# A change to a kernel

A Trainium2 kernel in raw Bass. Each change is traced through the code before it is run; then its result is given, and at the end why.

## The inputs

From the reference program:

~~~python
D_MODEL = 1024
BATCH = 1
SEQ = 256
DEPTH = 1
DEC_BATCH = 1
DEC_SEQ = 512
PAST_LEN = 128
GRID_W = 64
N_Q_HEADS = 8
N_KV_HEADS = 2
HEAD_DIM = 64
ATTN_W = N_Q_HEADS * HEAD_DIM
KV_W = N_KV_HEADS * HEAD_DIM
ROPE_THETA = 10000.0
Q_BLOCK = 128
SSD_HEADS = 8
SSD_HEAD_DIM = 64
D_INNER = SSD_HEADS * SSD_HEAD_DIM
SSD_GROUPS = 2
D_STATE = 128
D_CONV = 5
CHUNK = 128
CONV_CH = D_INNER + 2 * SSD_GROUPS * D_STATE
MIX_W = ATTN_W + D_INNER
_K0 = ATTN_W
_V0 = _K0 + KV_W
_Z0 = _V0 + KV_W
_XBC0 = _Z0 + D_INNER
_DT0 = _XBC0 + CONV_CH
IN_COLS = _DT0 + 2 * SSD_HEADS
N_EXPERTS = 16
CAPACITY_FACTOR = 2
D_EXPERT = 1024
PLE_DIM = 256
DN_ALPHA = (2.0 * DEPTH) ** 0.25
DN_BETA = (8.0 * DEPTH) ** -0.25
NORM_EPS = 1e-6
LN_EPS = 1e-5
kernel_name = "hymba_gqa_ssd_expert_choice_encoder"
~~~

The reference program's inputs, by name, type and shape:

~~~text
x_prompt: float32 [1, 256, 1024]
x_sample: float32 [1, 512, 1024]
p_prompt: float32 [1, 1, 256, 256]
p_sample: float32 [1, 1, 512, 256]
ln_in_g: float32 [1024]
ln_in_b: float32 [1024]
w_in: float32 [1, 1024, 2320]
q_norm_w: float32 [1, 64]
k_norm_w: float32 [1, 64]
conv_w: float32 [1, 5, 1024]
conv_b: float32 [1, 1024]
dt_bias: float32 [1, 2, 8]
a_log: float32 [1, 2, 8]
d_skip: float32 [1, 8]
ssd_norm_w: float32 [1, 512]
w_out: float32 [1, 1024, 1024]
ln1_g: float32 [1, 1024]
ln1_b: float32 [1, 1024]
w_router: float32 [1, 1024, 16]
w_e_gate: float32 [1, 16, 1024, 1024]
w_e_up: float32 [1, 16, 1024, 1024]
w_e_down: float32 [1, 16, 1024, 1024]
w_ple_gate: float32 [1, 1024, 1024]
b_ple_gate: float32 [1, 1024]
w_ple: float32 [1, 256, 1024]
ln2_g: float32 [1, 1024]
ln2_b: float32 [1, 1024]
~~~

## The kernel

This version passes the check below. Parts that the changes do not touch are left out, as marked.

~~~python
from contextlib import ExitStack
import numpy as np
import concourse.bass as bass
from concourse import mybir
ALU = mybir.AluOpType
ACT = mybir.ActivationFunctionType
F32 = mybir.dt.float32
F32R = mybir.dt.float32r
BF16 = mybir.dt.bfloat16
U32 = mybir.dt.uint32
I32 = mybir.dt.int32
X = mybir.AxisListType.X
P = 128
D = 1024
KD = D // P
HD = 64
NQ, NKV = 8, 2
NH = 8
GROUPS, HPG = 2, 4
NSTATE = 128
TAPS = 5
CONV = 1024
KC = CONV // P
NE = 16
PLE = 256
GRID_W = 64
THETA = 10000.0
NORM_EPS, LN_EPS = 1e-6, 1e-5
ALPHA = 2.0 ** 0.25
K0, V0, Z0, XBC0, DT0, IN_COLS = 512, 640, 768, 1280, 2304, 2320
NB = 6
NEG = -1e30
def shape_constants(lengths):
    i = np.arange(P)
    ident = np.eye(P)
    upto = (i[:, None] <= i[None, :]) * 1.0
    onward = (i[:, None] >= i[None, :]) * 1.0
    mask_f = np.where(upto > 0, 0.0, NEG)
    mask_b = np.where(onward > 0, 0.0, NEG)
    inv = THETA ** (-np.arange(HD // 4) / (HD // 4))
    cs = []
    for n in lengths:
        pos = np.stack([np.arange(n) // GRID_W, np.arange(n) % GRID_W], -1)
        ang = (pos[:, :, None] * inv).reshape(n // P, P, HD // 2)
        cs.append(np.stack([np.cos(ang), np.sin(ang)], 2))
    cs = np.concatenate(cs).transpose(1, 0, 2, 3).reshape(P, -1)
    return np.concatenate([ident, upto, onward, mask_f, mask_b, cs], 1).astype(np.float32)
def hymba_layer(nc, A, consts, out_prompt, out_sample):
    TP = A["x_prompt"].shape[1] // P
    TS = A["x_sample"].shape[1] // P
    NT = TP + TS
    T = NT * P
    SEQS = [(0, TP), (TP, TS)]
    CAPP, CAPS = TP * P * 2 // NE, TS * P * 2 // NE
    CAP = CAPP + CAPS
    PADW = TP * P + TS * P + 6
    CW = PADW - 4
    def conv_col(t):
        return t * P if t < TP else t * P + 2
    ctx = ExitStack()
    with ctx:
        def sb(name, shape, dt=F32):
            return ctx.enter_context(nc.sbuf_tensor(name, shape, dt))
        def sem(name):
            return ctx.enter_context(nc.semaphore(name))
        at = {}
        def sb_at(name, shape):
            t = sb(name, shape)
            at[name] = nc.sbuf_base - 4 * int(np.prod(shape[1:]))
            return t
        def over(name, base, skip, shape):
            return nc.alloc_sbuf_tensor_at(name, shape, F32R, offset=at[base] + 4 * skip).ap()
        ring = sb_at("ring", [P, 3, KD * 512])
        late = sb_at("late", [P, KC * (PADW + CW)])
        xa = sb_at("xa", [P, NT, D])
        xT = sb_at("xT", [P, KD, T])
        mix = sb_at("mix", [P, NT, D])
        kvd = sb("kvd", [P, NT, 272])
        cst = sb("cst", [P, 5 * P + NT * 64])
        gb_in = sb_at("gb_in", [P, 2, D])
        gB, bB = sb("gB", [P, D]), sb("bB", [P, D])
        ssdw = sb("ssdw", [P, 512])
        qkw = sb("qkw", [P, 2, HD])
        hpar = sb("hpar", [P, 3, 16])
        maskb = sb("maskb", [P, 2, P], BF16)
        identb = sb("identb", [P, P], BF16)
        ones = sb("ones", [P, P])
        wr = sb("wr", [P, KD, NE])
        cw = sb("cw", [P, KC, TAPS + 1])
        stats = sb("stats", [P, 2, 12])
        mv = sb("mv", [P, NT, 2])
        sd = sb("sd", [P, 2, NT])
        qks = sb("qks", [P, 2, 3, 10])
        dtw = sb("dtw", [P, 9, NT * 16])
        att = sb("att", [P, 3, NT * NQ])
        gss = sb("gss", [P, 3, NT * GROUPS])
        rt = sb("rt", [P, 1, NT * NE])
        rs6 = sb("rs6", [P, 3, NT])
        topv = sb("topv", [NE, CAP])
        topi = sb("topi", [NE, CAP], U32)
        gateT = sb("gateT", [CAP, NE])
        idxT = sb("idxT", [CAP, NE], I32)
        idx_now = sb("idx_now", [CAP, 2], I32)
        qksq = sb("qksq", [P, 640])
        ps = ctx.enter_context(nc.psum_tensor("ps", [P, 8, 512], F32))
        x1_rows = nc.dram_tensor("x1_rows", (T, D), F32, kind="Internal").ap()
        acc_rows = nc.dram_tensor("acc_rows", (T, D), F32, kind="Internal").ap()
        ident = cst[:, 0:P]
        topf = cst[0:NE, 3 * P:3 * P + CAP]
        upto, onward = cst[:, P:2 * P], cst[:, 2 * P:3 * P]
        masks = cst[:, 3 * P:5 * P]
        rope = cst[:, 5 * P:].rearrange("p (t c a f) -> p t c a f", t=NT, c=2, a=2)
        u_pad = late[:, 0:KC * PADW].rearrange("p (m c) -> p m c", m=KC)
        conv = late[:, KC * PADW:].rearrange("p (m c) -> p m c", m=KC)
        cw_rows = late[0:TAPS + 1, KC * PADW + 6 * CW:KC * PADW + 6 * CW + CONV]
        xtok = late[:, 0:NT * 512].rearrange("p (t c) -> p t c", t=NT)
        btok = late[:, NT * 512:NT * 768].rearrange("p (t c) -> p t c", t=NT)
        slot = [ring[:, j, :] for j in range(3)] + [late[:, j * 4096:(j + 1) * 4096] for j in range(3)]
# ... lines 119 to 124 left out
        NPREV = sum(n - 1 for _, n in SEQS)
        state = s0[:, 0:4 * NPREV * 256].rearrange("p (d g n c) -> p d g n c", d=2, g=2, n=NPREV)
        prob = s1[:, 0:2048].rearrange("p (b c) -> p b c", b=4)
        dec = s1[:, 2048:3072].rearrange("p (d h l) -> p d h l", d=2, h=HPG)
        msum = s1[:, 3072:3584].rearrange("p (h l) -> p h l", h=HPG)
        offm = s1[:, 3584:4096].rearrange("p (d c) -> p d c", d=2)
        xrows = late[:, KC * PADW:KC * PADW + 4 * CW]
        tri_r = over("tri_r", "late", NT * 768, [P, 2, P])
        a_r = [over(f"a_r{i}", "late", NT * 768 + 2 * P + i * NT * 16, [P, NT, 16]) for i in range(2)]
        probT = [xrows[:, 0:2048].rearrange("p (b c) -> p b c", b=4),
                 gb_in[:, :, :].rearrange("p a c -> p (a c)").rearrange("p (b c) -> p b c", b=4)]
        cbT = xrows[:, 2048:2176]
        yadd = xrows[:, 2176:2432]
        ysum = xrows[:, 2432:2688]
        ysq = xrows[:, 2688:2944]
        xsc = qksq[:, 0:512].rearrange("p (d c) -> p d c", d=2)
        rot = gb_in[:, 0, 0:512].rearrange("p (b c) -> p b c", b=2)
        mixf = mix[:, :, :].rearrange("p t c -> p (t c)")
        sig = mixf[:, 4 * D:5 * D].rearrange("p (b c) -> p b c", b=2)
        logitsT = gB[0:NE, 0:T]
        affw = [gB[0:NE, 0:T], bB[0:NE, 0:T]]
# ... lines 146 to 156 left out
        CH = 2 * D
        raw = [late[:, j * CH:(j + 1) * CH] for j in range(NB)]
        where = [("ring", 4), ("ring", 8), ("xT", 0), ("xT", 4), ("ring", 0), ("mix", 0)]
        high = [over(f"high{j}", b, o * D, [P, CH]) for j, (b, o) in enumerate(where)]
        where[3] = ("gb_in", -2)
# ... lines 162 to 172 left out
        s_prep = sem("s_prep")
# ... lines 174 to 193 left out
        s_cums = sem("s_cums")
# ... lines 195 to 209 left out
        s_edec = sem("s_edec")
# ... lines 211 to 214 left out
        s_cbs = sem("s_cbs")
# ... lines 216 to 273 left out
        COLS = {"q": (0, K0), "kv": (K0, 256), "z": (0, 512)}
        tr_units = [(s_xT, t + 1) for t in range(NT)] + [(s_cw, 1)] \
            + [(s_xB, t + 1) for t in range(NT)] + [(s_qkT, t + 1) for t in range(NT)]
        U_XB, U_QK = NT + 1, 2 * NT + 1
        att_units = [(t, 4 * i + j) for t in range(NT) for i in range(NKV) for j in range(4)]
        NU = len(att_units)
        NG = NU // 4
# ... lines 281 to 283 left out
        EARLY = 8
# ... lines 285 to 296 left out
        QC = D // (2 * P)
        FIRST, PER = 2 * QC, 3 * QC
        def buf(i):
            return i % NB
        def buf0(n):
            return (n + NB - FIRST % NB) % NB
        def seq(e, i):
            return PER * e + (FIRST - PER + i)
        def landed(e, i):
            before = [buf0(n) for n in range(FIRST)].count(buf(i))
            return 16 * (PER // NB) * (e - 1) + 16 * (before + 1 + i // NB)
        DT, ANEG, ACUM, NACUM, EA, WDEC, CD, W1, W2 = range(9)
        def d16(r):
            return dtw[:, r, :].rearrange("p (t c) -> p t c", t=NT)
        block = ctx.enter_context(nc.Block())
        class Chain:
            def __init__(self, eng, s):
                self.eng, self.s, self.n = eng, s, 0
            def step(self, ins):
                self.n += 1
                ins.then_inc(self.s, 1)
            def settle(self):
                self.eng.wait_ge(self.s, self.n)
            def link(self, ins):
                self.step(ins)
                self.settle()
        @block.sync
        def _(sp):
# ... lines 325 to 327 left out
            def xtile(name, i):
                return A[name][0][i * P:(i + 1) * P, :]
            def bc(ap):
                return ap.partition_broadcast(P)
            def load_x(t):
                src = xtile("x_prompt", t) if t < TP else xtile("x_sample", t - TP)
                sp.dma_start(xa[:, t, :], src).then_inc(s_xin[t], 16)
            load_x(0)
            sp.dma_start(cst[:, 0:P], consts[:, 0:P]).then_inc(s_const, 16)
            sp.dma_start(gA, bc(A["ln_in_g"])).then_inc(s_const, 16)
            sp.dma_start(bA, bc(A["ln_in_b"])).then_inc(s_const, 16)
# ... lines 339 to 343 left out
            sp.dma_start(wkv[:, :, 256:272],
                         win[:, :, DT0:IN_COLS]).then_inc(s_slot[1], 16)
            sp.dma_start(cst[:, P:], consts[:, P:]).then_inc(s_tab, 16)
            for t in range(3, NT):
                load_x(t)
# ... lines 349 to 364 left out
            def load_wout(j, h):
                c = slice(h * 512, (h + 1) * 512)
                for i in range(2):
                    rows = A["w_out"][0][i * 256:(i + 1) * 256, c].rearrange("(k p) c -> p k c", p=HD)
                    sp.dma_start(slotk[j][i * HD:(i + 1) * HD, 0:4, :], rows).then_inc(s_slot[j], 16)
                sp.dma_start(slotk[j][:, 4:8, :], wout[:, 4:8, c]).then_inc(s_slot[j], 16)
# ... lines 371 to 384 left out
            def load(j, w, e, q):
                sp.dma_start(raw[j].rearrange("p (k c) -> p k c", k=2),
                             w[e, :, 2 * q:2 * q + 2, :]).then_inc(s_raw[j], 16)
# ... lines 388 to 418 left out
            for s in s_acc:
                sp.wait_ge(s, 16 * NT)
        @block.gpsimd
        def _(pool):
            ch = Chain(pool, s_pool)
            nc.gpsimd.memset(ones[:], 1.0)
            for c0, w in ((0, 2), (2 + TP * P, 2), (4 + T, 2)):
                nc.gpsimd.memset(u_pad[:, :, c0:c0 + w], 0.0)
            pool.wait_ge(s_const, 16 * 3)
            pool.wait_ge(s_tab, 16)
            nc.gpsimd.tensor_copy(maskb[:], masks.rearrange("p (d l) -> p d l", d=2))
            nc.gpsimd.tensor_copy(identb[:], ident).then_inc(s_prep, 1)
            pool.wait_ge(s_xa, NT)
            for t in range(NT):
                pool.wait_ge(s_rr, t + 1)
                for src, h0, n, w in ((mix[:, t, 0:512], 0, NQ, 0), (kvd[:, t, 0:P], NQ, NKV, 1)):
                    v = src.rearrange("p (h c) -> p h c", c=HD)
                    rs = qks[:, t % 2, 2, h0:h0 + n].unsqueeze(2).broadcast_to([P, n, HD])
                    ch.link(nc.gpsimd.tensor_tensor(v, v, rs, ALU.mult))
                    wb = qkw[:, w, :].unsqueeze(1).broadcast_to([P, n, HD])
# ... lines 439 to 452 left out
                pool.wait_ge(s_rope, t + 1)
            pool.wait_ge(s_cums, 2)
            pool.wait_ge(s_xB, NT)
            for n, (d, t, g, i, first) in enumerate(upd):
# ... lines 457 to 463 left out
            pool.wait_ge(s_proj, len(groups))
            nc.gpsimd.memset(kz, 0.0).then_inc(s_kz, 1)
            def heads(ap):
                return ap.rearrange("p (h c) -> p h c", h=HPG)
            def normalise(u):
                L = seq_of[att_units[u][0]][1] * P
                pool.wait_ge(s_rc, u + 1)
                nc.gpsimd.tensor_scalar(prob[:, u % 4, 0:L], prob[:, u % 4, 0:L], att[:, 2, u:u + 1], None,
                                        ALU.mult).then_inc(s_pn, 1)
            def ssd_sums(n):
                t, g = ssd_units[n]
                pool.wait_ge(s_tfb, n + 1)
                if n:
                    pool.wait_ge(s_y, n)
                nc.gpsimd.tensor_tensor(msum, dec[:, 0], dec[:, 1], ALU.add).then_inc(s_m, 1)
                if n:
                    pool.wait_ge(s_yo, n)
# ... lines 481 to 489 left out
            def gate(n):
                t, g = ssd_units[n]
                pool.wait_ge(s_yo, n + 1)
                z = mix[:, t, 512 + g * 256:512 + (g + 1) * 256]
                nc.gpsimd.tensor_tensor(z, ysum, z, ALU.mult).then_inc(s_yz, 1)
            pool.wait_ge(s_param, 16 * 11)
            for i in range(NU + 1):
# ... lines 497 to 505 left out
            def gather():
                pool.indirect_dma_start(xe, None, x1_rows,
                                        bass.IndirectOffsetOnAxis(ap=idx_now[:, 0:1], axis=0)
                                        ).then_inc(s_gath, 16)
# ... lines 510 to 524 left out
            def scatter():
                pool.indirect_dma_start(acc_rows, bass.IndirectOffsetOnAxis(ap=idx_now[:, 1:2], axis=0),
                                        ye, None, compute_op=ALU.add).then_inc(s_scat, 16)
            def pick(col, e):
                return nc.gpsimd.tensor_copy(idx_now[:, col:col + 1], idxT[:, bass.ds(e, 1)])
# ... lines 530 to 548 left out
            for t in range(NT - 1):
                pool.wait_ge(s_ln_g, t + 1)
                nc.gpsimd.tensor_tensor(fin[:, t, :], fin[:, t, :], bB[:], ALU.add).then_inc(s_y2, 1)
        @block.scalar
        def _(act):
            ch = Chain(act, s_act)
            nvar = [0]
            def root():
                nvar[0] += 1
                act.wait_ge(s_var, nvar[0])
            def copy(o, i):
                return nc.scalar.activation(o, i, ACT.Copy)
            def x_std(t):
                root()
                nc.scalar.activation(sd[:, 0, t:t + 1], sd[:, 0, t:t + 1], ACT.Sqrt).then_inc(s_std, 1)
            def xT_out(t):
                act.wait_ge(s_tr, t + 1)
                b = 2 * (t % 2)
                for half in range(2):
                    last = copy(xT[:, 4 * half:4 * half + 4, t * P:(t + 1) * P],
                                ps[:, b + half, :].rearrange("p (k c) -> p k c", k=4))
                last.then_inc(s_xT, 1)
# ... lines 571 to 574 left out
            for g in groups:
# ... lines 576 to 579 left out
                if g[0] == "q":
                    copy(mix[:, g[1], 0:512].rearrange("p (j i c) -> p i j c", i=2, j=4),
                         bank.rearrange("p (i j c) -> p i j c", i=2, j=4)).then_inc(s_projo, 1)
                    if g[1] + 1 < NT:
                        xT_out(g[1] + 1)
                elif g[0] == "kv":
                    copy(kvd[:, g[1], :], bank[:, 0:272]).then_inc(s_projo, 1)
                elif g[0] == "xbc":
                    a, w = SEQS[g[2]]
                    c0 = 2 + a * P + 2 * g[2]
                    copy(u_pad[:, g[1], c0:c0 + w * P], bank[:, 0:w * P]).then_inc(s_projo, 1)
                    if g[2] == 1 and g[1] < NT:
                        root()
                        nc.scalar.activation(qks[:, g[1] % 2, 1, :], qks[:, g[1] % 2, 0, :],
                                             ACT.Sqrt).then_inc(s_std, 1)
                    if g[1:] == (NT, 1):
                        act.wait_ge(s_dt1, 1)
                        nc.scalar.activation(dtw[:, W1, :], dtw[:, W1, :], ACT.Exp)
                        nc.scalar.activation(hpar[:, 1, :], hpar[:, 1, :], ACT.Exp).then_inc(s_dt2, 1)
                        act.wait_ge(s_dt1, 2)
                        nc.scalar.activation(dtw[:, ACUM, :], dtw[:, W2, :], ACT.Ln).then_inc(s_dt2, 1)
                else:
                    if g[1] == 0:
                        for m in range(KC):
                            act.wait_ge(s_conv, m + 1)
                            nc.scalar.activation(conv[:, m, :], conv[:, m, :], ACT.Silu).then_inc(s_silu, 1)
                        act.wait_ge(s_proj, n + 1)
                    nc.scalar.activation(mix[:, g[1], 512:D], ps[:, 4 + n % 2, :], ACT.Silu).then_inc(s_projo, 1)
                    if g[1] == 0:
                        act.wait_ge(s_cums, 1)
                        nc.scalar.activation(dtw[:, EA, :], dtw[:, ACUM, :], ACT.Exp)
                        nc.scalar.activation(dtw[:, WDEC, :], dtw[:, W1, :], ACT.Exp)
                        nc.scalar.activation(dtw[:, CD, :], dtw[:, CD, :], ACT.Exp).then_inc(s_ecum, 1)
                    elif g[1] <= 3:
                        for t in (2 * g[1] - 2, 2 * g[1] - 1):
                            u = U_XB + t
                            act.wait_ge(s_tr, u + 1)
# ... lines 617 to 630 left out
            def probabilities(u):
                L = seq_of[att_units[u][0]][1] * P
                act.wait_ge(s_max, u + 1)
                if u >= 4:
                    act.wait_ge(s_pt, u - 3)
                nc.scalar.activation(prob[:, u % 4, 0:L], ps[:, u % 3, 0:L], ACT.Exp,
                                     bias=att[:, 0, u:u + 1], scale=HD ** -0.5,
                                     accum_out=att[:, 1, u:u + 1]).then_inc(s_exp, 1)
            def decays(n, d):
                t, g = ssd_units[n]
                act.wait_ge(s_dec, n + 1)
                if n:
                    act.wait_ge(s_m, n)
                for h in range(HPG):
                    c = d * NH + g * HPG + h
                    last = nc.scalar.activation(dec[:, d, h], ps[:, 5 + d, h * P:(h + 1) * P],
                                                ACT.Exp, bias=d16(NACUM)[:, t, c:c + 1])
                last.then_inc(s_edec, 1)
            def squares(n):
                t, g = ssd_units[n]
                act.wait_ge(s_yz, n + 1)
                if n:
                    act.wait_ge(s_gs, n)
                nc.scalar.activation(ysq, mix[:, t, 512 + g * 256:512 + (g + 1) * 256], ACT.Square,
                                     accum_out=gss[:, 0, n:n + 1]).then_inc(s_gs, 1)
            def group_root(a, b):
                root()
                nc.scalar.activation(gss[:, 1, a:b], gss[:, 1, a:b], ACT.Sqrt).then_inc(s_std, 1)
            for i in range(NU + 1):
                if i < NU:
                    probabilities(i)
                if i % 2 == 0 and i:
                    u = i - 1
                    act.wait_ge(s_rc, u + 1)
                    v = prob[:, u % 4, 0:seq_of[att_units[u][0]][1] * P]
                    nc.scalar.activation(v, v, ACT.Copy, scale=att[:, 2, u:u + 1]).then_inc(s_pna, 1)
                if i < NU:
                    if i % 4 < 2:
# ... lines 669 to 675 left out
            def mix_turned(t):
                act.wait_ge(s_tr, 3 * NT + 1 + t + 1)
                copy(xT[:, 4:8, t * P:(t + 1) * P],
                     ps[:, t % 4, :].rearrange("p (k c) -> p k c", k=4)).then_inc(s_mixT, 1)
# ... lines 680 to 686 left out
            def sigmoid(u):
                act.wait_ge(s_pg, u + 1)
                if u >= 2:
                    act.wait_ge(s_acc[u % 2], 16 * (u // 2))
                nc.scalar.activation(sig[:, u % 2, :], ps[:, 2 * (u % 2), :], ACT.Sigmoid).then_inc(s_sig, 1)
# ... lines 692 to 706 left out
            act.wait_ge(s_lgd, 1)
            nc.scalar.activation(rt[:, 0, :], rt[:, 0, :], ACT.Exp).then_inc(s_lge, 1)
            def split(j, landings):
                act.wait_ge(s_raw[j], landings)
                copy(high[j], raw[j]).then_inc(s_high, 1)
            def split0(n):
                if n >= NB:
                    act.wait_ge(s_used, n - NB + 1)
                split(buf0(n), 16 * (n // NB + 1))
            def split_next(e, i):
                act.wait_ge(s_used, seq(e, i) - NB + 1)
                split(buf(i), landed(e, i))
            def high8(dst, done):
                for half in range(2):
                    last = copy(dst[0][:, 4 * half:4 * half + 4, :],
                                ps[:, 6 + half, 0:4 * CAP].rearrange("p (k c) -> p k c", k=4))
                last.then_inc(done, 1)
            def rows_high(e):
                act.wait_ge(s_xeT_p, e + 1)
                high8(xeT, s_xeT_h)
            def hid_high(e):
                act.wait_ge(s_hT_p, e + 1)
                high8(hidT, s_hT_h)
            def silu(e, first=False):
                act.wait_ge(s_used, (QC if first else seq(e, QC)))
                nc.scalar.activation(hid, ps[0:CAP, 0:2, :].rearrange("p b c -> p (b c)"),
                                     ACT.Silu).then_inc(s_hs, 1)
# ... lines 734 to 781 left out
            for t in range(NT):
# ... lines 783 to 785 left out
                nc.scalar.activation(fin[:, t, :], fin[:, t, :], ACT.Identity, bias=mv[:, t, 1:2],
                                     scale=sd[:, 1, t:t + 1]).then_inc(s_ln_z, 1)
        @block.vector
        def _(dve):
            ch = Chain(dve, s_dve)
            nroot = [0]
            def ln_stats(t, src, eps):
                for half in range(2):
                    ch.step(nc.vector.bn_stats(stats[:, t % 2, 6 * half:6 * half + 6],
                                               src[:, half * 512:(half + 1) * 512]))
                ch.settle()
                ch.link(nc.vector.bn_aggr(mv[:, t, :], stats[:, t % 2, :]))
                nc.vector.tensor_scalar(sd[:, 0, t:t + 1], mv[:, t, 1:2], eps, None, ALU.add).then_inc(s_var, 1)
            def ln_apply(t, x, o, g, b, done, landed=None):
                nroot[0] += 1
                dve.wait_ge(s_std, nroot[0])
                ch.link(nc.vector.reciprocal(sd[:, 1, t:t + 1], sd[:, 0, t:t + 1]))
                ch.link(nc.vector.tensor_scalar(o, x, mv[:, t, 0:1], sd[:, 1, t:t + 1], ALU.subtract, ALU.mult))
                if landed:
                    dve.wait_ge(*landed)
                ch.link(nc.vector.tensor_tensor(o, o, g[:], ALU.mult))
                nc.vector.tensor_tensor(o, o, b[:], ALU.add).then_inc(done, 1)
            for t in range(NT):
                dve.wait_ge(s_xin[t], 16)
# ... lines 810 to 816 left out
            def qk_rms(t):
# ... lines 818 to 826 left out
                nc.vector.tensor_scalar(qks[:, t % 2, 0, :], qks[:, t % 2, 0, :], 1.0 / HD, NORM_EPS, ALU.mult,
                                        ALU.add).then_inc(s_var, 1)
                nroot[0] += 1
                dve.wait_ge(s_std, nroot[0])
                nc.vector.reciprocal(qks[:, t % 2, 2, :], qks[:, t % 2, 1, :]).then_inc(s_rr, 1)
            def conv_tile(m):
                dve.wait_ge(s_projo, gidx["xbc", m, 1] + 1)
                ch.link(nc.vector.tensor_scalar(conv[:, m, :], u_pad[:, m, 0:CW], cw[:, m, 0:1],
                                                cw[:, m, TAPS:TAPS + 1], ALU.mult, ALU.add))
                for j in range(1, TAPS):
                    ins = nc.vector.scalar_tensor_tensor(conv[:, m, :], u_pad[:, m, j:j + CW], cw[:, m, j:j + 1],
                                                         conv[:, m, :], ALU.mult, ALU.add)
                    if j == TAPS - 1:
                        ins.then_inc(s_conv, 1)
                    else:
                        ch.link(ins)
            dve.wait_ge(s_param, 16 * 11)
            dve.wait_ge(s_prep, 1)
            def dt_first():
                raw = kvd[:, :, 256:272]
                ch.link(nc.vector.tensor_tensor(d16(DT), raw, hpar[:, 0, :].unsqueeze(1).broadcast_to([P, NT, 16]),
                                                ALU.add))
                nc.vector.scalar_tensor_tensor(dtw[:, W1, :], dtw[:, DT, :], -1.0, dtw[:, DT, :], ALU.mult,
                                               ALU.min).then_inc(s_dt1, 1)
                dve.wait_ge(s_dt2, 1)
                nc.vector.tensor_scalar(dtw[:, W2, :], dtw[:, W1, :], 1.0, None, ALU.add).then_inc(s_dt1, 1)
                dve.wait_ge(s_dt1, 2)
            for m in range(KC):
# ... lines 855 to 869 left out
                                           hpar[:, 1, :].unsqueeze(1).broadcast_to([P, NT, 16]), ALU.mult,
                                           ALU.mult).then_inc(s_a, 1)
            conv_tile(KC - 1)
            dve.wait_ge(s_tab, 16)
            dve.wait_ge(s_conv, KC)
            dve.wait_ge(s_a, 1)
            nc.vector.tensor_copy(tri_r, cst[:, P:3 * P].rearrange("p (d l) -> p d l", d=2))
            ch.link(nc.vector.tensor_copy(a_r[0], d16(ANEG)))
            nc.vector.tensor_tensor(a_r[1], d16(ANEG), a_r[0], ALU.subtract).then_inc(s_ar, 1)
            dve.wait_ge(s_cum, 1)
            cum = ps[:, 6, 0:NT * 16].rearrange("p (d t h) -> p t d h", d=2, h=NH)
            tot = ps[:, 7, 0:NT * 16]
            a4 = dtw[:, ACUM, :].rearrange("p (t d h) -> p t d h", d=2, h=NH)
            ch.step(nc.vector.tensor_copy(dtw[:, CD, :], tot))
            ch.link(nc.vector.tensor_copy(a4, cum))
            ch.step(nc.vector.tensor_scalar(dtw[:, NACUM, :], dtw[:, ACUM, :], -1.0, None, ALU.mult))
            nc.vector.tensor_tensor(dtw[:, W1, :], dtw[:, CD, :], dtw[:, ACUM, :], ALU.subtract).then_inc(s_cums, 1)
            dve.wait_ge(s_ecum, 1)
            nc.vector.tensor_tensor(dtw[:, WDEC, :], dtw[:, WDEC, :], dtw[:, DT, :], ALU.mult).then_inc(s_cums, 1)
            for n, (d, t, g, i, first) in enumerate(upd):
                dve.wait_ge(s_st, n + 1)
                new = state[:, d, g, i, :]
                prod = ps[:, 6 + n % 2, 0:256]
                if first:
                    nc.vector.tensor_copy(new, prod).then_inc(s_sts, 1)
                else:
# ... lines 896 to 899 left out
                    ch.link(nc.vector.tensor_tensor(o, old, w.unsqueeze(2).broadcast_to([P, HPG, HD]), ALU.mult))
                    nc.vector.tensor_tensor(new, new, prod, ALU.add).then_inc(s_sts, 1)
            def row_max(u):
                L = seq_of[att_units[u][0]][1] * P
                dve.wait_ge(s_sc, u + 1)
                ch.link(nc.vector.reduce_max(att[:, 2, u:u + 1], ps[:, u % 3, 0:L], X))
                nc.vector.tensor_scalar(att[:, 0, u:u + 1], att[:, 2, u:u + 1], -(HD ** -0.5), None,
                                        ALU.mult).then_inc(s_max, 1)
            def pt_out(u):
                n = seq_of[att_units[u][0]][1]
                dve.wait_ge(s_pt, u + 1)
                if u >= 8:
                    dve.wait_ge(s_pv, u // 4 - 1)
                nc.vector.tensor_copy(probT[u // 4 % 2][:, 0:n, (u % 4) * P:(u % 4 + 1) * P],
                                      ps[:, 3, 0:n * P].rearrange("p (b c) -> p b c", c=P)).then_inc(s_pts, 1)
            def att_out(G):
                t, i = G // NKV, G % NKV
                dve.wait_ge(s_pv, G + 1)
                nc.vector.tensor_copy(mix[i * HD:(i + 1) * HD, t, 0:512],
                                      ps[i * HD:(i + 1) * HD, 4, :]).then_inc(s_ao, 1)
            def weights(n):
                t, g = ssd_units[n]
                dve.wait_ge(s_cb, n + 1)
                if n:
                    dve.wait_ge(s_tfb, n)
                nc.vector.tensor_copy(cbT, ps[:, 7, 0:P]).then_inc(s_cbs, 1)
                dve.wait_ge(s_cbs, n + 1)
                dve.wait_ge(s_edec, 2 * n + 2)
                for d in range(2):
                    for h in range(HPG):
                        c = d * NH + g * HPG + h
                        v = dec[:, d, h]
                        last = nc.vector.scalar_tensor_tensor(v, v, d16(DT)[:, t, c:c + 1], cbT,
                                                              ALU.mult, ALU.mult)
                last.then_inc(s_tfb, 1)
                dve.wait_ge(s_off, n + 1)
                if n:
                    dve.wait_ge(s_t, n)
                for d in range(2):
                    if (d, t) in prev_at:
# ... lines 940 to 945 left out
            def y_out(n):
                dve.wait_ge(s_y, n + 1)
                dve.wait_ge(s_t, n + 1)
                if n:
                    dve.wait_ge(s_yz, n)
                nc.vector.tensor_tensor(ysum, yadd, ps[:, 7, 0:256], ALU.add).then_inc(s_yo, 1)
            def group_var(a, b):
                dve.wait_ge(s_gs, b)
                nc.vector.tensor_scalar(gss[:, 1, a:b], gss[:, 0, a:b], 1.0 / 256, NORM_EPS, ALU.mult,
                                        ALU.add).then_inc(s_var, 1)
            def group_scale(a, b):
                nroot[0] += 1
                dve.wait_ge(s_std, nroot[0])
                ch.link(nc.vector.reciprocal(gss[:, 2, a:b], gss[:, 1, a:b]))
            def group_norm(n):
                t, g = ssd_units[n]
                y = mix[:, t, 512 + g * 256:512 + (g + 1) * 256]
                nc.vector.scalar_tensor_tensor(y, y, gss[:, 2, n:n + 1], ssdw[:, g * 256:(g + 1) * 256],
                                               ALU.mult, ALU.mult).then_inc(s_ssd, 1)
# ... lines 965 to 989 left out
            for t in range(NT):
                dve.wait_ge(s_o, t + 1)
                b = 4 + 2 * (t % 2)
                nc.vector.scalar_tensor_tensor(xa[:, t, :], xa[:, t, :], ALPHA,
                                               ps[:, b:b + 2, :].rearrange("p b c -> p (b c)"),
                                               ALU.mult, ALU.add).then_inc(s_res, 1)
                dve.wait_ge(s_res, t + 1)
                ln_stats(t, xa[:, t, :], LN_EPS)
                ln_apply(t, xa[:, t, :], xa[:, t, :], gB, bB, s_x1)
            def base(u):
                h, t = ple_units[u]
                dve.wait_ge(s_sig, u + 1)
                b = sig[:, u % 2, :]
                ch.link(nc.vector.tensor_tensor(b, b, ps[:, 2 * (u % 2) + 1, :], ALU.mult))
                nc.vector.scalar_tensor_tensor(b, xa[:, t, h * 512:(h + 1) * 512], ALPHA, b, ALU.mult,
                                               ALU.add).then_inc(s_base, 1)
            base(0)
            base(1)
# ... lines 1008 to 1033 left out
            ch.link(nc.vector.tensor_copy(topf[:, CAPP:CAP], topi[:, CAPP:CAP]))
            nc.vector.tensor_scalar(topf[:, CAPP:CAP], topf[:, CAPP:CAP], float(TP * P), None, ALU.add).then_inc(s_top, 1)
            base(5)
            base(6)
            dve.wait_ge(s_topT, 1)
            nc.vector.tensor_copy(idxT[:], ps[0:CAP, 5, 0:NE]).then_inc(s_idx, 1)
            nc.vector.tensor_copy(gateT[:], ps[0:CAP, 5, NE:2 * NE]).then_inc(s_idx, 1)
            def split(j):
                nc.vector.tensor_tensor(low[j], raw[j], high[j], ALU.subtract).then_inc(s_low, 1)
            def split0(n):
                dve.wait_ge(s_high, n + 1)
                split(buf0(n))
            def split_next(e, i):
                dve.wait_ge(s_high, seq(e, i) + 1)
                split(buf(i))
# ... lines 1049 to 1052 left out
            def low8(dst, ready, n, done):
                dve.wait_ge(ready, n)
                for half in range(2):
                    k = slice(4 * half, 4 * half + 4)
                    last = nc.vector.tensor_tensor(
                        dst[1][:, k, :], ps[:, 6 + half, 0:4 * CAP].rearrange("p (k c) -> p k c", k=4),
                        dst[0][:, k, :], ALU.subtract)
                last.then_inc(done, 1)
            def rows_low(e):
                low8(xeT, s_xeT_h, e + 1, s_xeT)
            def hid_low(e):
                low8(hidT, s_hT_h, e + 1, s_hT)
            def hidden(e, first=False):
                dve.wait_ge(s_used, (2 * QC if first else seq(e, 2 * QC)))
                dve.wait_ge(s_hs, e + 1)
                nc.vector.tensor_tensor(hid, hid, ps[0:CAP, 2:4, :].rearrange("p b c -> p (b c)"),
                                        ALU.mult).then_inc(s_hid, 1)
            def ye_out(e, gate, first=False):
                if not first:
                    dve.wait_ge(s_scat, 16 * e)
                dve.wait_ge(s_used, seq(e + 2, 0) if not isinstance(e, int) or e < NE - 1 else seq(NE, QC))
                nc.vector.tensor_scalar(ye, ps[0:CAP, 4:6, :].rearrange("p b c -> p (b c)"), gate, None,
                                        ALU.mult).then_inc(s_ye, 1)
# ... lines 1076 to 1124 left out
            def last_stats(t):
                dve.wait_ge(s_fin[t], 16)
                ln_stats(t, fin[:, t, :], LN_EPS)
            def last_scalars(t):
                nroot[0] += 1
                dve.wait_ge(s_std, nroot[0])
                ch.link(nc.vector.reciprocal(sd[:, 1, t:t + 1], sd[:, 0, t:t + 1]))
                nc.vector.tensor_scalar(mv[:, t, 1:2], mv[:, t, 0:1], sd[:, 1, t:t + 1], -1.0, ALU.mult,
                                        ALU.mult).then_inc(s_ln_s, 1)
# ... lines 1134 to 1141 left out
            dve.wait_ge(s_ln_g, NT)
            nc.vector.tensor_tensor(fin[:, NT - 1, :], fin[:, NT - 1, :], bB[:], ALU.add).then_inc(s_y2_last, 1)
        @block.tensor
        def _(pe):
# ... lines 1146 to 1160 left out
            def eight(src):
                return [[(j * P, src[:, (4 * half + j) * P:(4 * half + j + 1) * P]) for j in range(4)]
                        for half in range(2)]
# ... lines 1164 to 1212 left out
            def cumulate():
                pe.wait_ge(s_a, 1)
                pe.wait_ge(s_projo, gidx["z", 0])
                pe.wait_ge(s_tab, 16)
                nc.tensor.matmul(ps[:, 6, 0:NT * NH], upto, an[:, :, 0:NH], start=True, stop=True)
                nc.tensor.matmul(ps[:, 6, NT * NH:2 * NT * NH], onward, an[:, :, NH:16], start=True, stop=True)
                pe.wait_ge(s_prep, 1)
                nc.tensor.matmul(ps[:, 7, 0:NT * 16], ones[:], dtw[:, ANEG, :], start=True,
                                 stop=True).then_inc(s_cum, 1)
            def x_token_major(t):
                c = conv_col(t)
                pe.wait_ge(s_silu, KC)
                unit([[(m * P, conv[:, m, c:c + P]) for m in range(4)],
                      [(m * P, conv[:, 4 + m, c:c + P]) for m in range(2)]])
            def chunk_state(n):
                d, t, g, i, first = upd[n]
                pe.wait_ge(s_ws, n + 1)
                pe.wait_ge(s_xB, NT)
                if n >= 2:
                    pe.wait_ge(s_sts, n - 1)
                else:
                    pe.wait_ge(s_cums, 1)
                nc.tensor.matmul(ps[:, 6 + n % 2, 0:256], btok[:, t, g * P:(g + 1) * P], xsc[:, n % 2, :],
                                 start=True, stop=True).then_inc(s_st, 1)
            pe.wait_ge(s_slot[1], 48)
            for t, g in enumerate(z_groups):
# ... lines 1239 to 1250 left out
            def scores(u):
                t, h = att_units[u]
                a, n = seq_of[t]
                if u >= 3:
                    pe.wait_ge(s_exp, u - 2)
                nc.tensor.matmul(ps[:, u % 3, 0:n * P], qT[:, h % 4, t * P:(t + 1) * P],
                                 kz[:, h // 4, a * P:(a + n) * P], start=True, stop=True).then_inc(s_sc, 1)
            def turn(u):
                n = seq_of[att_units[u][0]][1]
                if u % 2:
                    pe.wait_ge(s_pna, u // 2 + 1)
                else:
                    pe.wait_ge(s_pn, u // 2 + 1)
                if u:
                    pe.wait_ge(s_pts, u)
                for b in range(n):
                    last = nc.tensor.transpose(ps[:, 3, b * P:(b + 1) * P], prob[:, u % 4, b * P:(b + 1) * P], ident)
                last.then_inc(s_pt, 1)
            def pv(G):
                a, n = seq_of[G // NKV]
                pe.wait_ge(s_pts, 4 * G + 4)
                if G:
                    pe.wait_ge(s_ao, G)
                for b in range(n):
                    last = nc.tensor.matmul(ps[:, 4, :], kvd[:, a + b, P:2 * P], probT[G % 2][:, b, :],
                                            start=(b == 0), stop=(b == n - 1))
                last.then_inc(s_pv, 1)
            def decay(n):
                t, g = ssd_units[n]
                if n:
                    pe.wait_ge(s_offm, n)
                    pe.wait_ge(s_edec, 2 * n)
                for d in range(2):
                    bank = ps[:, 5 + d, :]
                    for h in range(HPG):
                        c = d * NH + g * HPG + h
                        nc.tensor.matmul(bank[:, h * P:(h + 1) * P], identb[:], maskb[:, d, :],
                                         start=True, stop=False)
                        for i in range(2):
                            last = nc.tensor.matmul(bank[:, h * P:(h + 1) * P],
                                                    a_r[i][:, t, c:c + 1].broadcast_to([P, P]), tri_r[:, d, :],
                                                    start=False, stop=(i == 1))
                last.then_inc(s_dec, 1)
            def cb(n):
                t, g = ssd_units[n]
                cc = conv_col(t)
                if n:
                    pe.wait_ge(s_yo, n)
                nc.tensor.matmul(ps[:, 7, 0:P], conv[:, 4 + g, cc:cc + P],
                                 conv[:, 6 + g, cc:cc + P], start=True, stop=True).then_inc(s_cb, 1)
            def before(n):
                t, g = ssd_units[n]
                cc = conv_col(t)
                pe.wait_ge(s_edec, 2 * n + 2)
                for d in range(2):
                    if (d, t) in prev_at:
                        last = nc.tensor.matmul(ps[:, 5, d * 256:(d + 1) * 256], conv[:, 6 + g, cc:cc + P],
                                                state[:, d, g, prev_at[d, t], :], start=True, stop=True)
                last.then_inc(s_off, 1)
            def y(n):
                t, g = ssd_units[n]
                pe.wait_ge(s_m, n + 1)
                for h in range(HPG):
                    last = nc.tensor.matmul(ps[:, 7, h * HD:(h + 1) * HD], msum[:, h],
                                            xtok[:, t, (g * HPG + h) * HD:(g * HPG + h + 1) * HD],
                                            start=True, stop=True)
                last.then_inc(s_y, 1)
# ... lines 1318 to 1339 left out
            def mix_turn(t):
                pe.wait_ge(s_ssd, 2 * t + 2)
                if t >= 4:
                    pe.wait_ge(s_mixT, t - 3)
                for j in range(4):
                    last = nc.tensor.transpose(ps[:, t % 4, j * P:(j + 1) * P],
                                               mix[:, t, 512 + j * P:512 + (j + 1) * P], ident)
                last.then_inc(s_tr, 1)
# ... lines 1348 to 1361 left out
            def x1_turn(t):
                pe.wait_ge(s_x1, t + 1)
                if t < 2:
                    pe.wait_ge(s_pT, 1)
                else:
                    pe.wait_ge(s_x1T, t - 1)
                b = 2 * (t % 2)
                for j in range(KD):
                    last = nc.tensor.transpose(ps[:, b + j // 4, (j % 4) * P:(j % 4 + 1) * P],
                                               xa[:, t, j * P:(j + 1) * P], ident)
                last.then_inc(s_tr, 1)
# ... lines 1373 to 1441 left out
            nc.tensor.transpose(ps[0:CAP, 5, 0:NE], topf[:], ident[0:NE, 0:NE])
            nc.tensor.transpose(ps[0:CAP, 5, NE:2 * NE], topv[:], ident[0:NE, 0:NE]).then_inc(s_topT, 1)
            for u in range(6, 2 * NT - 1):
                ple_unit(u)
            def turn8(src, done):
                for j in range(KD):
                    last = nc.tensor.transpose(ps[:, 6 + j // 4, (j % 4) * CAP:(j % 4 + 1) * CAP],
                                               src[:, j * P:(j + 1) * P], ident[0:CAP, 0:CAP])
                last.then_inc(done, 1)
            def rows_turn(e):
                pe.wait_ge(s_gath, 16 * (e + 1))
                turn8(xe, s_xeT_p)
            def hid_turn(e):
                pe.wait_ge(s_hid, e + 1)
                turn8(hid, s_hT_p)
            def chunk(lhs, bank, q, j, n):
                pe.wait_ge(s_low, n + 1)
                for i in range(2):
                    k = 2 * q + i
                    for h in range(2):
                        c = slice(i * D + h * 512, i * D + (h + 1) * 512)
                        o = ps[0:CAP, bank + h, :]
                        nc.tensor.matmul(o, lhs[0][:, k, :], high[j][:, c], start=(k == 0), stop=False)
                        nc.tensor.matmul(o, lhs[0][:, k, :], low[j][:, c], start=False, stop=False)
                        last = nc.tensor.matmul(o, lhs[1][:, k, :], high[j][:, c], start=False,
                                                stop=(k == KD - 1))
                last.then_inc(s_used, 1)
            def gate(e):
                pe.wait_ge(s_xeT, e + 1)
                pe.wait_ge(s_hs, e)
                for q in range(QC):
                    chunk(xeT, 0, q, buf(q), seq(e, q))
            def up(e):
                pe.wait_ge(s_hid, e)
                for q in range(QC):
                    chunk(xeT, 2, q, buf(QC + q), seq(e, QC + q))
            def down(e, first=False, mid=None):
                pe.wait_ge(s_hT, e + 1)
                if not first:
                    pe.wait_ge(s_ye, e)
                for q in range(QC):
                    if q == QC // 2 and mid:
                        mid()
                    chunk(hidT, 4, q, buf(2 * QC + q), seq(e + 1, 2 * QC + q))
# ... lines 1486 to 1517 left out
NAMES = ["x_prompt", "x_sample", "p_prompt", "p_sample", "ln_in_g", "ln_in_b", "w_in", "q_norm_w",
# ... lines 1519 to 1521 left out
def kernel(**inputs):
# ... lines 1523 to 1526 left out
    for name in NAMES:
        a = np.ascontiguousarray(inputs[name])
        arrays[f"in_{name}"] = a
        A[name] = nc.dram_tensor(f"in_{name}", a.shape, mybir.dt.from_np(a.dtype), kind="ExternalInput").ap()
# ... lines 1531 to 1533 left out
    consts = nc.dram_tensor("shape_constants", c.shape, F32, kind="ExternalInput").ap()
    outs = [nc.dram_tensor(f"out_{i}", (1, n, D), F32, kind="ExternalOutput").ap()
# ... lines 1536 to 1540 left out
~~~

## The check

Each version is built for the chip and then run in the instruction-level simulator with its race detector on. The run must end, and the outputs must be finite and agree with the reference within bounds. A version can fail by a data race, a semaphore race, a deadlock, NaN or inf, wrong values, a read of memory that it has not written, or a refusal by the build. The simulator fills memory that was never written with NaN and refuses most reads of bytes that still belong to an earlier tile.

## Change 1, to the kernel above

~~~diff
--- before.py
+++ after.py
@@ -6,7 +6,6 @@
 ACT = mybir.ActivationFunctionType
 F32 = mybir.dt.float32
 F32R = mybir.dt.float32r
-BF16 = mybir.dt.bfloat16
 U32 = mybir.dt.uint32
 I32 = mybir.dt.int32
 X = mybir.AxisListType.X
@@ -29,14 +28,11 @@
 ALPHA = 2.0 ** 0.25
 K0, V0, Z0, XBC0, DT0, IN_COLS = 512, 640, 768, 1280, 2304, 2320
 NB = 6
-NEG = -1e30
 def shape_constants(lengths):
     i = np.arange(P)
     ident = np.eye(P)
     upto = (i[:, None] <= i[None, :]) * 1.0
     onward = (i[:, None] >= i[None, :]) * 1.0
-    mask_f = np.where(upto > 0, 0.0, NEG)
-    mask_b = np.where(onward > 0, 0.0, NEG)
     inv = THETA ** (-np.arange(HD // 4) / (HD // 4))
     cs = []
     for n in lengths:
@@ -44,7 +40,7 @@
         ang = (pos[:, :, None] * inv).reshape(n // P, P, HD // 2)
         cs.append(np.stack([np.cos(ang), np.sin(ang)], 2))
     cs = np.concatenate(cs).transpose(1, 0, 2, 3).reshape(P, -1)
-    return np.concatenate([ident, upto, onward, mask_f, mask_b, cs], 1).astype(np.float32)
+    return np.concatenate([ident, upto, onward, cs], 1).astype(np.float32)
 def hymba_layer(nc, A, consts, out_prompt, out_sample):
     TP = A["x_prompt"].shape[1] // P
     TS = A["x_sample"].shape[1] // P
@@ -76,14 +72,12 @@
         xT = sb_at("xT", [P, KD, T])
         mix = sb_at("mix", [P, NT, D])
         kvd = sb("kvd", [P, NT, 272])
-        cst = sb("cst", [P, 5 * P + NT * 64])
+        cst = sb("cst", [P, 3 * P + NT * 64])
         gb_in = sb_at("gb_in", [P, 2, D])
         gB, bB = sb("gB", [P, D]), sb("bB", [P, D])
         ssdw = sb("ssdw", [P, 512])
         qkw = sb("qkw", [P, 2, HD])
         hpar = sb("hpar", [P, 3, 16])
-        maskb = sb("maskb", [P, 2, P], BF16)
-        identb = sb("identb", [P, P], BF16)
         ones = sb("ones", [P, P])
         wr = sb("wr", [P, KD, NE])
         cw = sb("cw", [P, KC, TAPS + 1])
@@ -91,7 +85,7 @@
         mv = sb("mv", [P, NT, 2])
         sd = sb("sd", [P, 2, NT])
         qks = sb("qks", [P, 2, 3, 10])
-        dtw = sb("dtw", [P, 9, NT * 16])
+        dtw = sb("dtw", [P, 8, NT * 16])
         att = sb("att", [P, 3, NT * NQ])
         gss = sb("gss", [P, 3, NT * GROUPS])
         rt = sb("rt", [P, 1, NT * NE])
@@ -106,10 +100,10 @@
         x1_rows = nc.dram_tensor("x1_rows", (T, D), F32, kind="Internal").ap()
         acc_rows = nc.dram_tensor("acc_rows", (T, D), F32, kind="Internal").ap()
         ident = cst[:, 0:P]
-        topf = cst[0:NE, 3 * P:3 * P + CAP]
+        topf = cst[0:NE, P:P + CAP]
         upto, onward = cst[:, P:2 * P], cst[:, 2 * P:3 * P]
-        masks = cst[:, 3 * P:5 * P]
-        rope = cst[:, 5 * P:].rearrange("p (t c a f) -> p t c a f", t=NT, c=2, a=2)
+        tri = cst[:, P:3 * P].rearrange("p (d l) -> p d l", d=2)
+        rope = cst[:, 3 * P:].rearrange("p (t c a f) -> p t c a f", t=NT, c=2, a=2)
         u_pad = late[:, 0:KC * PADW].rearrange("p (m c) -> p m c", m=KC)
         conv = late[:, KC * PADW:].rearrange("p (m c) -> p m c", m=KC)
         cw_rows = late[0:TAPS + 1, KC * PADW + 6 * CW:KC * PADW + 6 * CW + CONV]
@@ -133,10 +127,10 @@
         a_r = [over(f"a_r{i}", "late", NT * 768 + 2 * P + i * NT * 16, [P, NT, 16]) for i in range(2)]
         probT = [xrows[:, 0:2048].rearrange("p (b c) -> p b c", b=4),
                  gb_in[:, :, :].rearrange("p a c -> p (a c)").rearrange("p (b c) -> p b c", b=4)]
-        cbT = xrows[:, 2048:2176]
-        yadd = xrows[:, 2176:2432]
-        ysum = xrows[:, 2432:2688]
-        ysq = xrows[:, 2688:2944]
+        cbT = xrows[:, 2048:2304].rearrange("p (d l) -> p d l", d=2)
+        yadd = xrows[:, 2304:2560]
+        ysum = xrows[:, 2560:2816]
+        ysq = xrows[:, 2816:3072]
         xsc = qksq[:, 0:512].rearrange("p (d c) -> p d c", d=2)
         rot = gb_in[:, 0, 0:512].rearrange("p (b c) -> p b c", b=2)
         mixf = mix[:, :, :].rearrange("p t c -> p (t c)")
@@ -305,7 +299,7 @@
         def landed(e, i):
             before = [buf0(n) for n in range(FIRST)].count(buf(i))
             return 16 * (PER // NB) * (e - 1) + 16 * (before + 1 + i // NB)
-        DT, ANEG, ACUM, NACUM, EA, WDEC, CD, W1, W2 = range(9)
+        DT, ANEG, ACUM, EA, WDEC, CD, W1, W2 = range(8)
         def d16(r):
             return dtw[:, r, :].rearrange("p (t c) -> p t c", t=NT)
         block = ctx.enter_context(nc.Block())
@@ -423,11 +417,10 @@
             ch = Chain(pool, s_pool)
             nc.gpsimd.memset(ones[:], 1.0)
             for c0, w in ((0, 2), (2 + TP * P, 2), (4 + T, 2)):
-                nc.gpsimd.memset(u_pad[:, :, c0:c0 + w], 0.0)
+                last = nc.gpsimd.memset(u_pad[:, :, c0:c0 + w], 0.0)
+            last.then_inc(s_prep, 1)
             pool.wait_ge(s_const, 16 * 3)
             pool.wait_ge(s_tab, 16)
-            nc.gpsimd.tensor_copy(maskb[:], masks.rearrange("p (d l) -> p d l", d=2))
-            nc.gpsimd.tensor_copy(identb[:], ident).then_inc(s_prep, 1)
             pool.wait_ge(s_xa, NT)
             for t in range(NT):
                 pool.wait_ge(s_rr, t + 1)
@@ -644,8 +637,10 @@
                 for h in range(HPG):
                     c = d * NH + g * HPG + h
                     last = nc.scalar.activation(dec[:, d, h], ps[:, 5 + d, h * P:(h + 1) * P],
-                                                ACT.Exp, bias=d16(NACUM)[:, t, c:c + 1])
-                last.then_inc(s_edec, 1)
+                                                ACT.Relu, bias=d16(ACUM)[:, t, c:c + 1], scale=-1.0)
+                ch.link(last)
+                v = dec[:, d].rearrange("p h l -> p (h l)")
+                nc.scalar.activation(v, v, ACT.Exp, scale=-1.0).then_inc(s_edec, 1)
             def squares(n):
                 t, g = ssd_units[n]
                 act.wait_ge(s_yz, n + 1)
@@ -873,7 +868,7 @@
             dve.wait_ge(s_tab, 16)
             dve.wait_ge(s_conv, KC)
             dve.wait_ge(s_a, 1)
-            nc.vector.tensor_copy(tri_r, cst[:, P:3 * P].rearrange("p (d l) -> p d l", d=2))
+            nc.vector.tensor_copy(tri_r, tri)
             ch.link(nc.vector.tensor_copy(a_r[0], d16(ANEG)))
             nc.vector.tensor_tensor(a_r[1], d16(ANEG), a_r[0], ALU.subtract).then_inc(s_ar, 1)
             dve.wait_ge(s_cum, 1)
@@ -882,7 +877,6 @@
             a4 = dtw[:, ACUM, :].rearrange("p (t d h) -> p t d h", d=2, h=NH)
             ch.step(nc.vector.tensor_copy(dtw[:, CD, :], tot))
             ch.link(nc.vector.tensor_copy(a4, cum))
-            ch.step(nc.vector.tensor_scalar(dtw[:, NACUM, :], dtw[:, ACUM, :], -1.0, None, ALU.mult))
             nc.vector.tensor_tensor(dtw[:, W1, :], dtw[:, CD, :], dtw[:, ACUM, :], ALU.subtract).then_inc(s_cums, 1)
             dve.wait_ge(s_ecum, 1)
             nc.vector.tensor_tensor(dtw[:, WDEC, :], dtw[:, WDEC, :], dtw[:, DT, :], ALU.mult).then_inc(s_cums, 1)
@@ -922,14 +916,15 @@
                 dve.wait_ge(s_cb, n + 1)
                 if n:
                     dve.wait_ge(s_tfb, n)
-                nc.vector.tensor_copy(cbT, ps[:, 7, 0:P]).then_inc(s_cbs, 1)
+                nc.vector.tensor_tensor(cbT, ps[:, 7, 0:P].unsqueeze(1).broadcast_to([P, 2, P]), tri,
+                                        ALU.mult).then_inc(s_cbs, 1)
                 dve.wait_ge(s_cbs, n + 1)
                 dve.wait_ge(s_edec, 2 * n + 2)
                 for d in range(2):
                     for h in range(HPG):
                         c = d * NH + g * HPG + h
                         v = dec[:, d, h]
-                        last = nc.vector.scalar_tensor_tensor(v, v, d16(DT)[:, t, c:c + 1], cbT,
+                        last = nc.vector.scalar_tensor_tensor(v, v, d16(DT)[:, t, c:c + 1], cbT[:, d, :],
                                                               ALU.mult, ALU.mult)
                 last.then_inc(s_tfb, 1)
                 dve.wait_ge(s_off, n + 1)
@@ -1284,12 +1279,10 @@
                     bank = ps[:, 5 + d, :]
                     for h in range(HPG):
                         c = d * NH + g * HPG + h
-                        nc.tensor.matmul(bank[:, h * P:(h + 1) * P], identb[:], maskb[:, d, :],
-                                         start=True, stop=False)
                         for i in range(2):
                             last = nc.tensor.matmul(bank[:, h * P:(h + 1) * P],
                                                     a_r[i][:, t, c:c + 1].broadcast_to([P, P]), tri_r[:, d, :],
-                                                    start=False, stop=(i == 1))
+                                                    start=(i == 0), stop=(i == 1))
                 last.then_inc(s_dec, 1)
             def cb(n):
                 t, g = ssd_units[n]
~~~

### Trace

1. Hunks in order.
 - `BF16`, `NEG`, `mask_f`, `mask_b` go; `shape_constants` returns ident, upto, onward, cs.
 - `cst` shrinks from 5P to 3P plus NT*64; `maskb` and `identb` go; `dtw` goes from 9 rows to 8.
 - `topf` moves to `cst[0:NE, P:P + CAP]`; `tri` is a new view of `cst[:, P:3*P]`; `rope` starts at 3P.
 - `cbT` doubles to [P, 2, P]; `yadd`, `ysum`, `ysq` shift by 128.
 - `NACUM` goes and later rows are renumbered.
 - Pool's `s_prep` increment moves to the last pad memset.
 - ACT `decays`: Exp becomes Relu, a link on `s_act`, then an in-place Exp.
 - DVE: `tri_r` comes from `tri`; the NACUM step goes; `cbT` is a masked product; the multiply reads `cbT[:, d, :]`.
 - PE `decay`: the mask matmul goes, and `start=(i == 0)`.

2. Constants and widths. TP = 2 and TS = 4, so NT = 6. The host array has 3*128 + 6*64 = 768 columns, and `cst` has 3*128 + 384 = 768. The loads `cst[:, 0:P]` and `cst[:, P:]` cover it, and the DRAM tensor takes `c.shape`. `rope` is `cst[:, 384:]`, 384 columns = 6*2*2*16. The widths agree. SBUF only shrinks. `gb_in` moves, but `at[name]` is computed from `nc.sbuf_base` after allocation, so overlays follow it.

3. Does `topf` in its new place destroy something live? CAP = 32 + 64 = 96, so it covers columns 128..223 on partitions 0..15, inside `upto`. Readers of `upto` are:
 - PE `cumulate`, whose last matmul increments `s_cum`, waited on by DVE;
 - DVE's copy to `tri_r`, before `s_cum`;
 - DVE's `cbT` product in `weights`, incrementing `s_cbs`, which DVE waits on at once with `dve.wait_ge(s_cbs, n + 1)`.

 The printed `topf` writes are DVE instructions after the x1 work, so every such read has completed. The loading DMA is covered by DVE's `dve.wait_ge(s_tab, 16)`. `topf` ends before `rope`. The first `topf` write, for columns below CAPP, is in omitted lines.

4. The shifted scratch. CW = 774 - 4 = 770, so `xrows` has 4*770 = 3080 columns. `cbT` is 2048..2303, `yadd` 2304..2559, `ysum` 2560..2815, `ysq` 2816..3071. All fit, are disjoint, and leave `probT[0]` at 0..2047 alone. The live conv rows 4 to 7 (B and C for `cb` and `before`) start at 3080, above 3072. In `late` the scratch spans 6192+2048 = 8240 to 9263. The old span 8240 to 9135 sat in the same `slot[5]` (8192..12287) and `raw[4]` (8192..10239), so no different later buffer is reached.

5. Is `s_prep` now too early? Its visible waiters are DVE before the convolutions, needing the pads, and PE before the `ones` matmul. Pool issues the `ones` memset, three pad memsets, then increments on the last. Each Q7 core takes instructions in order, and completion requires all eight cores, so the last memset's completion implies the others. The old increment also implied that Pool had passed `s_const` and `s_tab`. Which visible reader leaned on that? PE waits on `s_tab` itself in `cumulate`; DVE waits on `s_tab` before `tri_r`, and `weights` comes later; Pool keeps both waits before its rope work. No printed reader loses its cover.

6. The arithmetic of `decays`. PSUM holds cum[l] in every partition s: lhsT is a[k] broadcast and rhs is tri[k, l], k<=l forward and k>=l backward. The old value was exp(cum[l] - cum[s]) with masking. The new one is relu(-cum[l] + ACUM[s]), then exp of its negative. With a negative (`ANEG`), cum[s] - cum[l] is nonnegative for s<=l forward and s>=l backward, so Relu leaves the kept region alone except for diagonal rounding near zero. In the excluded region Relu gives 0, Exp gives 1, and `tri` multiplies it by 0. No infinity can arise, so no inf*0. ScalarE computes func(scale*in + bias), which fits.

7. Orientation of the mask. Old `mask_f` used `upto[s, l]` and `mask_b` used `onward[s, l]` with s on partitions. `tri[:, 0]` is upto and `tri[:, 1]` is onward, so d agrees. `ACUM` column c = d*8 + g*4 + h matches `a4`'s (t d h) layout.

8. ACT ordering. n = 0, d = 0: four Relus read bank 5 into `dec[:, 0]`; the fourth increments `s_act` and ACT waits on it. ACT is strict FIFO, so the first three have finished as well. Exp then reads and writes the same 512 columns at equal addresses and raises `s_edec` to 1; d = 1 does the same from bank 6, giving 2. DVE's `s_edec >= 2n+2` is met only after both Exps. For n = 7 the increments take it to 16, and DVE wants 16. Can `before(n)` overwrite bank 5 during a Relu? It waits for `s_edec` 2n+2, later than both. `decay(n)` waits on `s_edec` 2n and `s_offm` n, also later. Reuse of `dec`: `act.wait_ge(s_m, n)` follows Pool's sum, itself after `s_tfb` n. The ACT `Chain` counts its own steps, so the added links keep its waits matched to its increments, and a self-wait on a prior instruction cannot deadlock.

9. Is ACUM stable and visible to ACT? DVE links the `a4` copy, then the W1 instruction increments `s_cums`; ACT waits for `s_cums` 1 before its EA Exp. The removed NACUM step was not settled, and W1 needs only CD and ACUM, whose copies are settled: CD's copy precedes the linked one on the in-order queue. No printed line rewrites ACUM afterwards, and no printed line still names NACUM, `maskb` or `identb`; omitted ones cannot be checked.

10. The `cbT` product. in0 is `ps[:, 7, 0:P]` broadcast with step 0 to [P, 2, P], in1 is `tri` in SBUF, output is SBUF fp32. VectorE permits one PSUM tensor input, and sizes match at 256. `s_cb` n+1 guards the matmul, `s_tfb` n guards the previous readers of `cbT`, and `s_cbs` guards the new read. Bank 7 is next written by `y(n)` after `s_m` n+1, which needs `s_tfb` n+1, after this read. `scalar_tensor_tensor` has both SBUF inputs starting at partition 0.

11. PSUM flags in `decay`. For h = 0, i = 0 starts and overwrites its 128 columns, i = 1 adds and stops. For h = 1 the start clears the bank's bits but not the data, and h = 0 is already complete. The same holds through h = 3. Each column has its bit set by its own first matmul, so the second adds. Both operands are F32R, a legal pair. Removing the bf16 matmul removes only a zero or mask contribution. `s_ar` ordering for `a_r` and `tri_r` is in omitted PE lines and not altered.

12. Weighing. No certain fault was met. The riskiest new access is `topf` over `upto`, now read as late as the last `weights`; DVE's own `dve.wait_ge(s_cbs, n + 1)` closes it. Next is Exp after Relu in place, closed by `ch.link(last)`. What is left is omitted text that might use a removed name or lean on the earlier `s_prep`. The forecast is a pass.

Verdict before the run: it passes the check (chance of passing: 91 in 100).

### Result

The version passed the check.

## Why change 1 passed

A near version produced NaN or inf:

~~~text
NonfiniteError: dt.float32@ps_set+2816:[[4096, 128], [1, 128]]_acted has 617 nonfinite elements, 3.765869140625%
~~~

From that version to this one (the hunks that bear on the fault; 5 others are left out):

~~~diff
--- before.py
+++ after.py
@@ -640,6 +638,8 @@
                     c = d * NH + g * HPG + h
                     last = nc.scalar.activation(dec[:, d, h], ps[:, 5 + d, h * P:(h + 1) * P],
-                                                ACT.Exp, bias=d16(NACUM)[:, t, c:c + 1])
-                last.then_inc(s_edec, 1)
+                                                ACT.Relu, bias=d16(ACUM)[:, t, c:c + 1], scale=-1.0)
+                ch.link(last)
+                v = dec[:, d].rearrange("p h l -> p (h l)")
+                nc.scalar.activation(v, v, ACT.Exp, scale=-1.0).then_inc(s_edec, 1)
             def squares(n):
                 t, g = ssd_units[n]
@@ -928,5 +926,5 @@
                         v = dec[:, d, h]
                         last = nc.vector.scalar_tensor_tensor(v, v, d16(DT)[:, t, c:c + 1], cbT[:, d, :],
-                                                              ALU.min, ALU.mult)
+                                                              ALU.mult, ALU.mult)
                 last.then_inc(s_tfb, 1)
                 dve.wait_ge(s_off, n + 1)
~~~

The change drops the additive mask that put -1e30 into PSUM before the exponential. In the excluded half of a block, cum[l] - cum[s] is positive and can be large, so an unclamped Exp can overflow there, before `tri` masks anything. The line that prevents this is the Relu with `bias=d16(ACUM)[:, t, c:c + 1], scale=-1.0`. It forms max(cum[s] - cum[l], 0), and `nc.scalar.activation(v, v, ACT.Exp, scale=-1.0)` then has an exponent of at most 0. Excluded entries become exactly 1, and `cbT[:, d, :]`, already multiplied by `tri`, zeroes them.

The near version applied `ACT.Exp` directly to the sums, with a bias from `NACUM`, and limited the result to dt afterwards with `ALU.min`. The lines that form its `NACUM` are not printed. Its message names `ps` at 2816 = 5*512 + 256, which is bank 5, d = 0, h = 2. It reports 617 nonfinite elements of 128*128 = 16384 in the activation's result. The later min could bound an infinity, but the check, by its message, stops at the activation. The deciding rule is therefore the check's refusal of NaN or inf on the way; that the nonfinite values come from overflow is read from the code, where the positive exponents of the excluded half have no clamp, since the message gives no values. `ch.link(last)` orders Relu before Exp.

On a chip. No chip run of this version is shown, and a pass in the simulator leaves that open.

The trace in hindsight. The forecast was right. Step 6 decided it: it works out the sign of both halves, gives 0 after Relu and 1 after Exp in the excluded half, and states "No infinity can arise", which is what the near run tests. Step 12 names `topf` over `upto` as the riskiest access, while the near run shows the exponent's range as the place where a close variant broke; step 6 had closed that. The sign of `ANEG` in step 6 rests on its name, since the line that forms it is partly left out. The pass settles, for the simulator, the doubts about left-out uses of removed names and about the earlier `s_prep`.

To carry over. When an additive mask before an exponential is replaced by a multiplicative one after it, check the exponent's range in the excluded region, and that any clamp acts before the exponential, because the check refuses an infinity on the way even if a later min would bound it.
